# A change to a kernel

A Trainium2 kernel in raw Bass. Each change is traced through the code before it is run; then its result is given, and at the end why.

## The inputs

From the reference program:

~~~python
D_MODEL = 1024
BATCH = 1
SEQ = 512
DEPTH = 1
CHUNK = 64
MIX_WIDTH = D_MODEL
POOL_WIDTH = D_MODEL // 2
POOL_GROUPS = 4
POOL_GROUP_DIM = POOL_WIDTH // POOL_GROUPS
POOL_WINDOWS = (2, 4, 8, 16)
GDN_WIDTH = MIX_WIDTH - POOL_WIDTH
GDN_HEADS = 4
GDN_HEAD_DIM = GDN_WIDTH // GDN_HEADS
CONV_WIDTH = 4
D_FF = 4 * D_MODEL
EPS = 1e-6
IN_WIDTH = POOL_WIDTH + 4 * GDN_WIDTH + 2 * GDN_HEADS
DEPTH_2 = 2
N_MIXERS = 2
NEG_INF = -1e30
FORCE_SCORE = 1e9
N_HEADS = 16
HEAD_DIM = 64
N_KV_GROUPS = 4
HEADS_PER_GROUP = N_HEADS // N_KV_GROUPS
ATTN_WIDTH = N_HEADS * HEAD_DIM
KV_WIDTH = N_KV_GROUPS * HEAD_DIM
CMP_BLOCK = 32
CMP_STRIDE = 16
CMP_HIDDEN = 256
SEL_BLOCK = 64
SEL_TOPK = 16
WINDOW = 512
Q_BLOCK = 64
NSA_IN = ATTN_WIDTH + 6 * KV_WIDTH + 3 * N_HEADS + ATTN_WIDTH
SSM_WIDTH = D_MODEL
SSM_GROUP = 16
SSM_GROUPS = SSM_WIDTH // SSM_GROUP
SSM_STATE = 64
SCAN_CHUNK = 128
DT_MIN = 1e-3
DT_MAX = 1e-1
_drawn_inputs = setup_inputs
def setup_inputs(seed=0):
    out = dict(first_inputs(seed))
    for name, value in second_inputs(seed + 1).items():
        if name != "x":
            out[name + "_2"] = value
    return out
def setup_inputs(seed=0):
    import zlib
    import numpy as np
    out = dict(_drawn_inputs(seed))
    spreads = {}
    factors = {'norm_mix': 3.092,
     'gdn_norm': 7.112,
     'norm_mlp': 3.416,
     'l0_norm_2': 7.109,
     'l0_cmp_k_pe_2': 8.0,
     'l0_cmp_v_pe_2': 34.094,
     'l1_norm_2': 27.38,
     'l1_log_dt_2': 83.176,
     'l1_lambda_re_2': 200.0,
     'l1_lambda_im_2': 70.744,
     'l1_b_re_2': 139.92,
     'l1_b_im_2': 133.24,
     'l1_c_re_2': 130.688,
     'l1_c_im_2': 111.784,
     'final_norm_2': 23.804}
    for name, (base, spread) in spreads.items():
        noise = np.random.default_rng([zlib.crc32(name.encode()), seed]).standard_normal(out[name].shape)
        drawn = base * np.exp(spread * noise) if base else spread * noise
        out[name] = __import__('jax').numpy.asarray(drawn.astype(out[name].dtype))
    for name, factor in factors.items():
        out[name] = (out[name] * factor).astype(out[name].dtype)
    return out
~~~

## The kernel

This version passes the check below. Parts that the changes do not touch are left out, as marked.

~~~python
import numpy as np
import concourse.bass as bass
from concourse import mybir
from contextlib import ExitStack
STOP = 99
D = 1024
T = 512
KT = D // 128
TT = T // 128
EPS = 1e-6
NEG = -1e30
NHG = 4
CH = 64
NCH = T // CH
FT = 4 * D // 128
PAD = 16
PW = T + PAD
CONV = 4
NH = 16
NG = 4
DH = 64
CMPB, CMPS = 32, 16
NCMP = (T - CMPB) // CMPS + 1
SG = 64
SC = 16
SP = 64
FR = 8
NC8 = T // FR
NPAIR = SG // 2
SLOTS = dict(inp=20, out=8, up0=16, down0=16, up1=16, down1=16, nsa=16, val=4, zed=8, nout=8, sin=16, glu=16, sout=8)
TILES = dict(inp=20, out=8, up0=16, down0=8, up1=16, down1=8, nsa=16, val=4, zed=8, nout=8, sin=16, glu=16, sout=8)
def bases(counts):
    at, out = 0, {}
    for name, n in counts.items():
        out[name] = at
        at += n
    return out, at
SLOT0, NSLOT = bases(SLOTS)
TILE0, NTILE = bases(TILES)
_mid = round((2 * np.pi - 6.28125) * 2.0 ** 21) / 2.0 ** 21
TWO_PI = [6.28125, _mid, 2 * np.pi - 6.28125 - _mid]
PI32 = float(np.nextafter(np.float32(np.pi), np.float32(0)))
ROUND = 1.5 * 2.0 ** 23
CONST_W = dict(ident=128, ones=128, cumsum=128, block=128, half=256, maskneg=128, neg16=128,
               low32=128, low64=128, dist=512, cdist=TT * NCMP, cmask=TT * NCMP, slope=NH,
               invcount=4 * PAD)
CONST_AT, NCONST = bases(CONST_W)
PARAM_W = dict(norm_mix=8, norm_mlp=8, norm_final=8, l0_norm=8, l1_norm=8, final_norm=8,
               conv=12 * CONV, pool_scale=4, gdn_norm=1, a_log=16, dt_bias=16, kpe=CMPB // 2, vpe=CMPB // 2,
               d_skip=8, log_dt=NPAIR, lre=NPAIR, lim=NPAIR)
PARAM_AT, NPARAM = bases(PARAM_W)
def build(nc, A, scratch, out_dram):
    f32 = mybir.dt.float32
    ALU = mybir.AluOpType
    ACT = mybir.ActivationFunctionType
    AX = mybir.AxisListType
    i32 = mybir.dt.int32
    ctx = ExitStack()
    with ctx:
        def sb(name, shape):
            return ctx.enter_context(nc.sbuf_tensor(name, shape, f32))
        def sem(name):
            return ctx.enter_context(nc.semaphore(name))
        f32r = mybir.dt.float32r
        plan = [nc.sbuf_base + -nc.sbuf_base % 64]
        def place(name, shape, dtype=f32, over=None, at=0):
            size = 4 * int(np.prod(shape[1:]))
            if over is None:
                start = plan[0]
                plan[0] += size + -size % 64
            else:
                start = PLACE[over] + at
            PLACE[name] = start
            return nc.alloc_sbuf_tensor_at(name, shape, dtype, offset=start)
        PLACE = {}
        KB = 1024
        hT = place("hT", [128, KT, T])
        uT = place("uT", [128, KT, T])
        mixT = place("mixT", [128, KT, T])
        uH = place("uH", [128, KT, T], f32r, over="uT")
        uL = place("uL", [128, KT, T], f32r, over="mixT")
        RING_FF = 4
        RING = 4
# ... lines 84 to 87 left out
        bigB = place("bigB", [128, 16384])
        ffH = place("ffH", [128, FT // 2, T], f32r, over="bigA")
        ffL = place("ffL", [128, FT // 2, T], f32r, over="bigA", at=32 * KB)
        mH = place("mH", [128, KT, T], f32r, over="bigB")
        mL = place("mL", [128, KT, T], f32r, over="bigB", at=32 * KB)
# ... lines 93 to 99 left out
        ps = ctx.enter_context(nc.psum_tensor("ps", [128, 8, 512], f32))
        def const(name):
            a = CONST_AT[name]
            return consts[:, a:a + CONST_W[name]]
        def param(name):
            a = PARAM_AT[name]
            return params[:, a:a + PARAM_W[name]]
        def view(t, at, *dims):
            n = int(np.prod(dims))
            v = t[:, at:at + n]
            if len(dims) == 2:
                return v.rearrange("p (a b) -> p a b", b=dims[1])
            if len(dims) == 3:
                return v.rearrange("p (a b c) -> p a b c", b=dims[1], c=dims[2])
            return v
        uflat = uT[:, :, :].rearrange("p a b -> p (a b)")
        ident, ones = const("ident"), const("ones")
        projT = view(bigA, 0, 20, PW)
        qkvT = view(bigA, 20 * PW, 12, T)
        GA = TT * NHG * 128
# ... lines 120 to 124 left out
        A4T, Rr = urr
        kcT, val, AT, A8, Yy, Bm32, Bm64, aS = kbe, vb, Xx, Aa, A2, A2T, A4, A2
        gB = Mm
        abS = small[:, 0:32].rearrange("p (t c) -> p t c", c=8)
        w_ab = small[:, 32:96]
        gx, ga, ge, gl, gg, bta, gc, eg, ekd, beg = (small[:, 96 + 16 * i:112 + 16 * i] for i in range(10))
        nalog = small[:, 256:272]
        egl = small[:, 272:304]
        Sst = view(mixT[:, :, :].rearrange("p a b -> p (a b)"), 4 * T, 2, 512)
        vnew = mixT[:, 6, :]
        l2n = mixT[:, 4:6, :]
        sq_qk = view(bigB, 12288, 8, T)
        gdnO = view(uflat, 0, NHG, T)
        w_pool = view(bigB, 0, 4, 128)
        ptmp = [bigB[:, 1024:1024 + PW], bigB[:, 2048:2048 + PW]]
        pooled = view(bigB, 4096, 4, T)
        eps_ap, one_ap, zero_ap = small[:, 304:305], small[:, 305:306], small[:, 307:308]
# ... lines 142 to 163 left out
        UNITS = [(t, half, qt) for t in range(KT) for half in range(2) for qt in range(TT)]
# ... lines 165 to 173 left out
        BWT = [view(bigB, 4096 * i, NPAIR, 128) for i in range(2)]
# ... lines 175 to 181 left out
        CA = [view(uflat, 0, NPAIR, 128), view(mixT[:, :, :].rearrange("p a b -> p (a b)"), 0, NPAIR, 128)]
# ... lines 183 to 224 left out
        tile_evicted = sem("tile_evicted")
        rms_sq, rms_sum, rms_std, rms_out = sem("rms_squares"), sem("rms_sum"), sem("rms_std"), sem("rms_out")
# ... lines 227 to 229 left out
        ab_ready, ab_copied = sem("ab_ready"), sem("ab_copied")
        pooled_done, pool_mm, pool_out = sem("pooled"), sem("pool_product"), sem("pool_out")
        conv_step, conv_silu = sem("conv_step"), sem("conv_silu")
        l2_sq, l2_sum, l2_std, l2_out = sem("l2_squares"), sem("l2_sum"), sem("l2_std"), sem("l2_out")
        gate_a, gate_b = sem("gate_scalar_engine"), sem("gate_vector_engine")
        gate_mm = sem("gate_cumsum")
        row_mm, row_dec, row_exp, dec_exp = sem("row_sums"), sem("row_masked"), sem("row_exp"), sem("decay_ready")
# ... lines 237 to 242 left out
        m_lead, m_split = sem("mixed_lead"), sem("mixed_split")
        out_done = sem("out_written")
        LIM = {1: 40, 2: 40, 3: 40, 4: 184, 5: 256}.get(STOP, 2 * NSLOT)
        block = ctx.enter_context(nc.Block())
        ROUNDS = ["attn", "attnT", "ktok", "vtok", "gram", "AT", "A2", "A2T", "R2", "A4", "A4T", "R4",
                  "A8", "R8", "X32", "Y32", "R32", "X64", "Y64", "R64", "val", "kcT"]
        def hd(x, tt, h):
            return x[:, tt, h * 128:(h + 1) * 128]
        @block.sync
        def _(sp):
            for j in range(RING):
                sp.dma_start(raw[:, j, :], A["wstream"][j]).then_inc(half_loaded[j], 16)
            with sp.Fori(1, LIM // RING) as m:
                for j in range(RING):
                    sp.wait_ge(half_split, m * RING + j - RING + 1)
                    sp.dma_start(raw[:, j, :], A["wstream"][m * RING + j]).then_inc(half_loaded[j], 16)
            if STOP < 99:
                for q in (s_wab, s_wpool, s_param, s_const):
                    sp.wait_ge(q, 16)
        @block.tensor
        def _(pe):
            u_parts = (uH, uL)
            def rms_pe(n):
                for k in range(KT):
                    pe.wait_ge(rms_sq, n * KT + k + 1)
                    i = pe.matmul(ps[:, 4, :], ones, uT[:, k, :], start=k == 0, stop=k == KT - 1)
                i.then_inc(rms_sum, 1)
            def product(out, left, right, first, last):
                (lh, ll), (rh, rl) = left, right
                pe.matmul(out, lh, rh, start=first, stop=False)
                pe.matmul(out, lh, rl, start=False, stop=False)
                return pe.matmul(out, ll, rh, start=False, stop=last)
            def half_slot(out, n, j, right, first, last, ready=None):
                pe.wait_ge(half_split, n + 1)
                for k in range(4):
                    if ready is not None:
                        pe.wait_ge(ready[0], ready[1] + k + 1)
                    i = product(out, (wh[:, j, k * 128:(k + 1) * 128], wl[:, j, k * 128:(k + 1) * 128]),
                                right(k), first and k == 0, last and k == 3)
                i.then_inc(half_used, 1)
            def tile_group(name, m, x, first=False, ready=None):
                for t in range(4):
                    if not first:
                        pe.wait_ge(tile_evicted, m * 4 + TILE0[name] + t - 3)
                    for h in range(2):
                        half_slot(ps[:, t, :], m * 8 + 2 * SLOT0[name] + 2 * t + h, (2 * t + h) % RING,
                                  lambda k: (x[0][:, h * 4 + k, :], x[1][:, h * 4 + k, :]), h == 0, h == 1,
                                  (ready[0], ready[1] + 4 * h) if ready is not None and t == 0 else None)
            def linear(name, x=(uH, uL), first=False, ready=None):
                tile_group(name, 0, x, first=first, ready=ready)
                with pe.Fori(1, TILES[name] // 4) as m:
                    tile_group(name, m, x)
            pe.wait_ge(s_const, 16)
            rms_pe(0)
            linear("inp", first=True, ready=(rms_out, 0))
            if STOP <= 1:
                return
            pe.wait_ge(wab_split, 2)
            for tt in range(TT):
                for k in range(KT):
                    tok = slice(tt * 128, (tt + 1) * 128)
                    i = product(ps[:, 5, tt * 8:(tt + 1) * 8], (uH[:, k, tok], uL[:, k, tok]),
                                (wabH[:, k * 8:(k + 1) * 8], wabL[:, k * 8:(k + 1) * 8]), k == 0, k == KT - 1)
            i.then_inc(ab_ready, 1)
            pe.wait_ge(s_wpool, 16)
            for g in range(4):
                pe.wait_ge(pooled_done, g + 1)
                pe.wait_ge(tile_evicted, TILES["inp"])
                pe.matmul(ps[:, g, :], w_pool[:, g, :], pooled[:, g, :], start=True, stop=True).then_inc(pool_mm, 1)
            for i in range(8):
                pe.wait_ge(l2_sq, i + 1)
                if i < 1:
                    pe.wait_ge(ab_copied, 1)
                if i >= 2:
                    pe.wait_ge(l2_std, i - 1)
                pe.matmul(ps[:, 4 + i % 2, :], ones, sq_qk[:, i, :], start=True, stop=True).then_inc(l2_sum, 1)
            pe.wait_ge(gate_b, 2)
            pe.wait_ge(pool_out, 4)
            pe.matmul(ps[:, 0, 0:16], const("cumsum"), gg, start=True, stop=True)
            pe.matmul(ps[:, 0, 16:32], const("block"), gg, start=True, stop=True)
            for c in range(2):
                i = pe.matmul(ps[:, 0, 32 + 16 * c:48 + 16 * c], const("half")[:, 128 * c:128 * c + 128], gg,
                              start=True, stop=True)
            i.then_inc(gate_mm, 1)
            for tt in range(TT):
                if tt == 0:
                    pe.wait_ge(gate_b, 3)
                    pe.wait_ge(l2_std, 8)
                for h in range(NHG):
                    i = pe.matmul(ps[:, 4 + tt, h * 128:(h + 1) * 128], hd(gB, tt, h), const("cumsum"),
                                  start=True, stop=True)
                i.then_inc(row_mm, 1)
            if STOP <= 2:
                return
            def qk(i, tt, h):
                return qkvT[:, i * 4 + h, tt * 128:(tt + 1) * 128]
            def operands(name, tt, h):
# ... lines 340 to 361 left out
                    "kcT": lambda: (hd(kbe, tt, h), hd(Rr, tt, h)),
                }[name]()
            pe.wait_ge(l2_out, 8)
            pe.wait_ge(dec_exp, TT)
            pe.wait_ge(row_exp, TT)
            for r, name in enumerate(ROUNDS):
                for tt in range(TT):
# ... lines 369 to 382 left out
            for c in range(NCH):
                tt, half = c // 2, c % 2
                P = slice(64 * half, 64 * half + 64)
                S = Sst[:, c % 2, :]
# ... lines 387 to 468 left out
            for tt in range(TT):
                if tt >= 2:
                    pe.wait_ge(cs_x, tt - 1)
                for t in range(KT):
                    for half in range(2):
                        P = slice(64 * half, 64 * half + 64)
# ... lines 475 to 487 left out
            def scores(u):
                t, half, qt = UNITS[u]
                P = slice(64 * half, 64 * half + 64)
                W = (qt + 1) * 128
                if u >= 2:
                    pe.wait_ge(at_s, u - 1)
                for b in range(2):
                    i = pe.matmul(ps[:, u % 2 * 2 + b, 0:W], nsT[P, t, qt * 128:(qt + 1) * 128],
                                  nsT[P, 12 + 2 * b + t // 4, 0:W], start=True, stop=True)
                i.then_inc(at_qk, 1)
            def turn(u):
                t, half, qt = UNITS[u]
                pe.wait_ge(at_p, u + 1)
                if u >= 1:
                    pe.wait_ge(at_ev, u)
                for b in range(2):
                    for kt in range(qt + 1):
                        i = pe.transpose(ps[:, 4 + b, kt * 128:(kt + 1) * 128], prob[:, u % 3, b, kt * 128:(kt + 1) * 128], ident)
                i.then_inc(at_t, 1)
# ... lines 507 to 554 left out
            def lag_kernel(m):
                if m >= 2:
                    pe.wait_ge(k_ev, m - 1)
                for q in range(4):
                    for half in range(2):
                        pair = m * 4 + q
                        P = slice(64 * half, 64 * half + 64)
# ... lines 562 to 569 left out
            def chunk_outputs(m):
                if m >= 2:
                    pe.wait_ge(y_ev, m - 1)
                for q in range(8):
                    for half in range(2):
                        pair = m * 8 + q
                        g = 2 * pair + half
                        P = slice(64 * half, 64 * half + 64)
# ... lines 578 to 605 left out
        def _(act):
            count = [0]
            def own(i):
                count[0] += 1
                i.then_inc(acc_, 1)
                act.wait_ge(acc_, count[0])
# ... lines 612 to 614 left out
            act.dma_start(w_ab, A["w_ab"]).then_inc(s_wab, 16)
            act.dma_start(bigB[:, 0:512], A["w_pool"]).then_inc(s_wpool, 16)
            def rms_act(n):
                for k in range(KT):
                    act.activation(uT[:, k, :], hT[:, k, :], ACT.Square).then_inc(rms_sq, 1)
                act.wait_ge(rms_sum, n + 1)
                act.activation(rms[:, :], ps[:, 4, :], ACT.Sqrt, scale=1.0 / D, bias=eps_ap).then_inc(rms_std, 1)
            full = [0]
            def lead(dst):
                n = full[0]
                full[0] += 1
                act.wait_ge(x_full, n + 1)
                act.activation(dst, xs[:, n % 2, :], ACT.Copy).then_inc(x_lead, 1)
            act.wait_ge(s_x, 16)
            act.wait_ge(pads0, 3)
            rms_act(0)
            for k in range(KT):
                lead(uH[:, k, :])
            def evict(name, lo, hi, f):
                with act.Fori(lo // 4, hi // 4) as m:
                    for j in range(4):
                        act.wait_ge(half_used, m * 8 + 2 * SLOT0[name] + 2 * j + 2)
                        f(m * 4 + j, ps[:, j, :]).then_inc(tile_evicted, 1)
            def silu_convolved(lo):
                with act.Fori(lo, lo + 4) as n:
                    act.wait_ge(conv_step, n * 4 + 4)
                    act.activation(qkvT[:, n, :], qkvT[:, n, :], ACT.Silu).then_inc(conv_silu, 1)
                    if lo < 8:
                        act.wait_ge(conv_silu, n + 1)
                        act.activation(sq_qk[:, n, :], qkvT[:, n, :], ACT.Square).then_inc(l2_sq, 1)
            evict("inp", 0, 12, lambda n, p: act.activation(projT[:, n, PAD:PW], p, ACT.Copy))
            silu_convolved(0)
            evict("inp", 12, 16, lambda n, p: act.activation(projT[:, n, PAD:PW], p, ACT.Copy))
            silu_convolved(4)
            evict("inp", 16, 20, lambda n, p: act.activation(projT[:, n, PAD:PW], p, ACT.Silu))
            silu_convolved(8)
            for g in range(4):
                act.wait_ge(pool_mm, g + 1)
                act.activation(mixT[:, g, :], ps[:, g, :], ACT.Copy, scale=param("pool_scale")[:, g:g + 1]).then_inc(pool_out, 1)
            for i in range(8):
                act.wait_ge(l2_sum, i + 1)
                if i >= 2:
                    act.wait_ge(l2_out, i - 1)
                act.activation(l2n[:, i % 2, :], ps[:, 4 + i % 2, :], ACT.Sqrt, bias=eps_ap).then_inc(l2_std, 1)
            act.wait_ge(gate_b, 1)
            own(act.activation(ge, ga, ACT.Exp, scale=-1.0))
            act.activation(gl, ge, ACT.Ln, bias=one_ap).then_inc(gate_a, 1)
            act.activation(nalog, param("a_log"), ACT.Exp).then_inc(gate_a, 1)
            act.activation(bta.rearrange("p (t h) -> p t h", h=4), abS[:, :, 4:8], ACT.Sigmoid).then_inc(gate_a, 1)
            act.wait_ge(gate_b, 4)
            act.activation(eg, ps[:, 0, 0:16], ACT.Exp).then_inc(gate_a, 1)
            act.activation(egl, ps[:, 0, 32:64], ACT.Exp).then_inc(gate_a, 1)
            act.activation(ekd, gl, ACT.Exp).then_inc(gate_a, 1)
            for tt in range(TT):
                act.wait_ge(row_dec, tt + 1)
                for h in range(NHG):
                    i = act.activation(hd(dec, tt, h), hd(dec, tt, h), ACT.Exp, bias=gc[:, tt * 4 + h:tt * 4 + h + 1])
                i.then_inc(dec_exp, 1)
            for tt in range(TT):
                act.wait_ge(row_mm, tt + 1)
                act.activation(A4T[:, tt, :], ps[:, 4 + tt, :], ACT.Exp).then_inc(row_exp, 1)
            act.wait_ge(rnd_ev, 4 * (ROUNDS.index("gram") + 1))
            act.wait_ge(pool_out, 4)
            for g in range(4):
                act.activation(mH[:, g, :], mixT[:, g, :], ACT.Copy).then_inc(m_lead, 1)
            if STOP <= 3:
                return
            for c in range(NCH):
                act.wait_ge(sc_o, c + 1)
                src = ps[:, 5 + 2 * (c % 2), 0:NHG * CH].rearrange("p (h c) -> p h c", c=CH)
                act.activation(gdnO[:, :, c * CH:(c + 1) * CH], src, ACT.Copy).then_inc(sc_oe, 1)
            act.wait_ge(sc_oe, NCH)
            sq = urr[1].rearrange("p a b -> p (a b)")
            for h in range(NHG):
                act.activation(sq[:, h * T:(h + 1) * T], gdnO[:, h, :], ACT.Square).then_inc(go_sq, 1)
            for h in range(NHG):
                act.wait_ge(go_sum, h + 1)
                act.activation(qkvT[:, h, :], ps[:, 4 + h, :], ACT.Sqrt, scale=1.0 / 128, bias=eps_ap).then_inc(go_std, 1)
            for h in range(NHG):
                lead(mH[:, 4 + h, :])
            act.wait_ge(tile_evicted, TILE0["out"] + 8)
            rms_act(1)
            for x, n in enumerate("kv"):
# ... lines 698 to 702 left out
            for part in range(2):
                name = f"up{part}"
                if part:
                    act.wait_ge(tile_evicted, TILE0[name])
                with act.Fori(0, FT // 8) as m:
                    for j in range(4):
                        act.wait_ge(half_used, m * 8 + 2 * SLOT0[name] + 2 * j + 2)
                        act.activation(relu[:, j, :], ps[:, j, :], ACT.Relu).then_inc(tile_evicted, 1)
                        act.wait_ge(tile_evicted, m * 4 + TILE0[name] + j + 1)
                        act.wait_ge(ff_room, m * 4 + part * FT // 2 + j + 1)
                        act.activation(squared[:, j, :], relu[:, j, :], ACT.Square).then_inc(ff_sq, 1)
# ... lines 714 to 750 left out
            for n in range(len(UNITS) + 2):
                if n < len(UNITS):
                    t, half, qt = UNITS[n]
                    W = (qt + 1) * 128
# ... lines 755 to 759 left out
                if n >= 2:
                    u = n - 2
                    W = (UNITS[u][2] + 1) * 128
# ... lines 763 to 784 left out
            def store_b(c):
                for ri in range(2):
                    for q in range(2):
                        act.wait_ge(bt_mm, c * 4 + ri * 2 + q + 1)
                        act.activation(BWT[ri].rearrange("p g c -> p (g c)")[:, (c * 8 + q * 4) * 128:(c * 8 + q * 4 + 4) * 128],
                                       ps[:, 4 + q, :], ACT.Copy).then_inc(bt_ev, 1)
# ... lines 791 to 810 left out
            def store_kernel(m):
                act.wait_ge(k_mm, m + 1)
                n = m % 4
                act.activation(Kl[:, n * 8:n * 8 + 8, :].rearrange("p (q h) c -> p h q c", h=2),
                               ps[0:SC, m % 2 * 2:m % 2 * 2 + 2, :].rearrange("p h (q c) -> p h q c", c=128),
                               ACT.Copy).then_inc(k_ev, 1)
            def fill_lags(part):
                act.wait_ge(k_ev, (part + 1) * 4)
                for j in range(FR):
                    act.dma_start(Tm[112 - 16 * j:128 - 16 * j, :, 16 * j:128], Kl[:, :, 0:128 - 16 * j]).then_inc(t_in, 16)
            def store_y(part):
                for m in range(2 * part, 2 * part + 2):
                    act.wait_ge(y_mm, m + 1)
                    act.activation(uc[:, m * 16:m * 16 + 16, :].rearrange("p (q h) c -> p h q c", h=2),
                                   ps[:, 4 + m % 2 * 2:6 + m % 2 * 2, :].rearrange("p h (q c) -> p h q c", c=NC8),
                                   ACT.Copy).then_inc(y_ev, 1)
                act.wait_ge(y_ev, 2 * part + 2)
                act.dma_start(scratch["y"][part], uc[:, part * 32:part * 32 + 32, :]).then_inc(y_stored, 16)
            def load_y(part):
                act.wait_ge(y_stored, 16 * part + 16)
                by_group = scratch["y"][part].rearrange("(j c) (t g) n -> g c t j n", c=SC, g=8)
                for g in range(8):
                    for t in range(4):
                        act.dma_start(yF[16 * g:16 * g + 16, 4 * part + t, :].rearrange("p (j n) -> p j n", n=NC8),
                                      by_group[g, :, t]).then_inc(y_in, 16)
            def gelu(part):
                for k in range(4 * part, 4 * part + 4):
                    act.wait_ge(y_d, k + 1)
                    act.activation(yD[:, k, :], yD[:, k, :], ACT.Gelu_apprx_tanh).then_inc(y_act, 1)
                    act.wait_ge(y_act, k + 1)
                    act.activation(uH[:, k, :], yD[:, k, :], ACT.Copy).then_inc(y_lead, 1)
# ... lines 842 to 857 left out
            with act.Fori(0, 4) as m:
                for x in range(2):
                    act.wait_ge(half_used, m * 8 + 2 * SLOT0["glu"] + 4 * x + 4)
                    act.wait_ge(tile_evicted, m * 4 + TILE0["glu"] + 2 * x - 2)
                    act.activation(sg[:, x, :], ps[:, 2 * x + 1, :], ACT.Sigmoid).then_inc(glu_s, 1)
                for x in range(2):
                    act.wait_ge(glu_m, m * 2 + x + 1)
                    act.activation(mH[:, m * 2 + x, :], gprod[:, x, :], ACT.Copy).then_inc(glu_lead, 1)
            act.wait_ge(tile_evicted, NTILE)
            rms_act(5)
            act.wait_ge(rms_out, 6 * KT)
            act.dma_start(out_dram, hT[:, :, :]).then_inc(out_done, 16)
            act.wait_ge(out_done, 16)
        @block.gpsimd
        def _(pool):
            def split_weights(lo, hi):
                hi = min(hi, LIM)
                if hi <= lo:
                    return
                with pool.Fori(lo // RING, hi // RING) as m:
                    for j in range(RING):
                        pool.wait_ge(half_loaded[j], m * 16 + 16)
                        if lo:
                            pool.wait_ge(half_used, m * RING + j - RING + 1)
                        pool.tensor_tensor(wh[:, j, :], raw[:, j, :], zero_ap.to_broadcast([128, 512]), ALU.add).then_inc(half_lead, 1)
                        pool.wait_ge(half_lead, m * RING + j + 1)
                        pool.tensor_tensor(wl[:, j, :], raw[:, j, :], wh[:, j, :].bitcast(f32), ALU.subtract).then_inc(half_split, 1)
            pool.memset(projT[:, :, 0:PAD], 0.0).then_inc(pads0, 1)
            pool.memset(eps_ap, EPS).then_inc(pads0, 1)
            pool.memset(one_ap, 1.0).then_inc(pads0, 1)
            pool.memset(zero_ap, 0.0).then_inc(pads0, 1)
            pool.wait_ge(pads0, 4)
            def split_small(loaded, done, w, parts):
                pool.wait_ge(loaded, 16)
                pool.tensor_copy(parts[0][:, :], w).then_inc(done, 1)
                pool.wait_ge(done, 1)
                pool.tensor_tensor(parts[1][:, :], w, parts[0][:, :].bitcast(f32), ALU.subtract).then_inc(done, 1)
            split_weights(0, RING)
            split_weights(RING, 2 * 12)
            split_small(s_wab, wab_split, w_ab, (wabH, wabL))
            split_weights(2 * 12, 2 * SLOT0["out"] + RING)
            for g in range(4):
                pool.wait_ge(m_lead, g + 1)
                if g == 0:
                    pool.wait_ge(rnd_ev, 4 * (ROUNDS.index("A8") + 1))
                pool.tensor_tensor(mL[:, g, :], mixT[:, g, :], mH[:, g, :].bitcast(f32), ALU.subtract).then_inc(m_split, 1)
            split_weights(2 * SLOT0["out"] + RING, 2 * SLOT0["nsa"])
            split_small(s_wgate, wgate_split, w_gate, (wgH, wgL))
            split_weights(2 * SLOT0["nsa"], 2 * SLOT0["nout"] + RING)
# ... lines 907 to 916 left out
            pool.wait_ge(tables, 1)
            pool.wait_ge(half_used, 2 * SLOT0["glu"])
            for c in range(4):
                gs = slice(16 + c * 4, 20 + c * 4)
# ... lines 921 to 935 left out
        def _(dve):
            count = [0]
            def own(i):
                count[0] += 1
                i.then_inc(dvc, 1)
                dve.wait_ge(dvc, count[0])
            full, split = [0], [0]
            def rest(dst, leading):
                n = split[0]
                split[0] += 1
                dve.wait_ge(x_lead, n + 1)
                return dve.tensor_tensor(dst, xs[:, n % 2, :], leading.bitcast(f32), ALU.subtract)
            def rms_dve(n, weight, dst):
                dve.wait_ge(rms_std, n + 1)
                own(dve.reciprocal(rms[:, :], rms[:, :]))
                for k in range(KT + 1):
                    if k < KT:
# ... lines 953 to 959 left out
                        else:
                            dve.scalar_tensor_tensor(dst[:, k, :], hT[:, k, :], param(weight)[:, k:k + 1], rms[:, :],
                                                     ALU.mult, ALU.mult).then_inc(rms_out, 1)
                    if k and dst is None:
                        rest(uL[:, k - 1, :], uH[:, k - 1, :]).then_inc(rms_out, 1)
            def residual(name):
                with dve.Fori(0, 2) as m:
                    for j in range(4):
                        per = 2 * SLOTS[name] // TILES[name]
                        dve.wait_ge(half_used, (m * 4 + j + 1) * per + 2 * SLOT0[name])
                        dve.tensor_tensor(hT[:, m * 4 + j, :], hT[:, m * 4 + j, :], ps[:, j, :], ALU.add).then_inc(tile_evicted, 1)
            dve.wait_ge(s_param, 16)
            dve.wait_ge(s_x, 16)
# ... lines 973 to 976 left out
            for g in range(4):
                dve.wait_ge(tile_evicted, g + 1)
                w, src = 1, projT[:, g, :]
                for d in range(g + 1):
# ... lines 981 to 986 left out
                i = dve.tensor_tensor(pooled[:, g, :], mean[:, PAD:PW], projT[:, g, PAD:PW], ALU.subtract)
                i.then_inc(pooled_done, 1)
                dve.wait_ge(pooled_done, g + 1)
            cw = param("conv")
            with dve.Fori(0, 12) as n:
                dve.wait_ge(tile_evicted, n + 5)
                x = projT[:, n + 4, :]
                y = qkvT[:, n, :]
                dve.tensor_scalar(y, projT[:, n + 4, PAD - 3:PW - 3], cw[:, bass.ds(n * CONV, 1)], None, ALU.mult).then_inc(conv_step, 1)
                for i in range(1, CONV):
                    dve.wait_ge(conv_step, n * 4 + i)
                    dve.scalar_tensor_tensor(y, projT[:, n + 4, PAD - 3 + i:PW - 3 + i], cw[:, bass.ds(n * CONV + i, 1)], y,
                                             ALU.mult, ALU.add).then_inc(conv_step, 1)
            dve.wait_ge(ab_ready, 1)
            dve.tensor_copy(abS.rearrange("p t c -> p (t c)"), ps[:, 5, 0:32]).then_inc(ab_copied, 1)
            dve.wait_ge(ab_copied, 1)
            own(dve.tensor_tensor(gx.rearrange("p (t h) -> p t h", h=4), abS[:, :, 0:4],
                                  param("dt_bias").rearrange("p (t h) -> p t h", h=4), ALU.add))
            own(dve.tensor_scalar(gg, gx, -1.0, None, ALU.mult))
            dve.tensor_tensor(ga, gx, gg, ALU.max).then_inc(gate_b, 1)
            for i in range(8):
                dve.wait_ge(l2_std, i + 1)
                own(dve.reciprocal(l2n[:, i % 2, :], l2n[:, i % 2, :]))
                dve.scalar_tensor_tensor(qkvT[:, i, :], qkvT[:, i, :], 128 ** -0.5 if i < 4 else 1.0, l2n[:, i % 2, :],
                                         ALU.mult, ALU.mult).then_inc(l2_out, 1)
            dve.wait_ge(gate_a, 3)
            own(dve.scalar_tensor_tensor(gx, gx, 0.0, gl, ALU.max, ALU.add))
            dve.scalar_tensor_tensor(gg, gx, -1.0, nalog, ALU.mult, ALU.mult).then_inc(gate_b, 1)
            dve.wait_ge(gate_b, 2)
            dve.wait_ge(pool_mm, 4)
            dve.tensor_copy(gB.rearrange("p t (h c) -> p (t h) c", c=128),
                            gg.unsqueeze(2).to_broadcast([128, 16, 128])).then_inc(gate_b, 1)
            dve.wait_ge(gate_mm, 1)
            own(dve.tensor_copy(gc, ps[:, 0, 0:16]))
            dve.tensor_tensor(gl, ps[:, 0, 16:32], gc, ALU.subtract).then_inc(gate_b, 1)
            dve.wait_ge(gate_a, 4)
            own(dve.tensor_tensor(beg, bta, eg, ALU.mult))
            mneg = const("maskneg").unsqueeze(1).to_broadcast([128, 4, 128])
            for tt in range(TT):
                dve.wait_ge(row_mm, tt + 1)
                dve.scalar_tensor_tensor(dec[:, tt, :].rearrange("p (h c) -> p h c", c=128),
                                         ps[:, 4 + tt, :].rearrange("p (h c) -> p h c", c=128), -1.0, mneg,
                                         ALU.mult, ALU.add).then_inc(row_dec, 1)
            if STOP <= 2:
                return
            dve.wait_ge(dec_exp, TT)
            dve.wait_ge(gate_a, 6)
            def masked(dst, tt, mask):
                return dve.tensor_tensor(dst[:, tt, :].rearrange("p (h c) -> p h c", c=128),
                                         Mm[:, tt, :].rearrange("p (h c) -> p h c", c=128),
                                         const(mask).unsqueeze(1).to_broadcast([128, 4, 128]), ALU.mult)
# ... lines 1038 to 1041 left out
                    def by_head(dst, scalars):
                        for h in range(NHG):
                            i = dve.tensor_scalar(hd(dst, tt, h), p[:, h * 128:(h + 1) * 128],
                                                  scalars[:, tt * 4 + h:tt * 4 + h + 1], None, ALU.mult)
                        return i
# ... lines 1047 to 1090 left out
            for c in range(NCH):
                tt, half = c // 2, c % 2
                P = slice(64 * half, 64 * half + 64)
# ... lines 1094 to 1137 left out
            for x, name in enumerate(("kpe", "vpe")):
                for g in range(NG):
                    for par in range(2):
                        P = slice(64 * par, 64 * par + 64)
# ... lines 1142 to 1154 left out
            def wide(x):
                return x.unsqueeze(2).to_broadcast([128, NH, NCMP])
# ... lines 1157 to 1174 left out
            def shift(u):
                t, half, qt = UNITS[u]
                W = (qt + 1) * 128
# ... lines 1178 to 1189 left out
            def weigh(u):
                t, half, qt = UNITS[u]
                W = (qt + 1) * 128
                dve.wait_ge(at_e, u + 1)
                own(dve.reciprocal(asum[:, u % 3, :], asum[:, u % 3, :]))
                own(dve.tensor_tensor(asum[:, u % 3, :], asum[:, u % 3, :], gate[:, qt, 1:3, half * 8 + t], ALU.mult))
                for b in range(2):
                    i = dve.tensor_scalar(prob[:, u % 3, b, 0:W], prob[:, u % 3, b, 0:W], asum[:, u % 3, b:b + 1], None, ALU.mult)
                i.then_inc(at_p, 1)
            def finish(t):
                dve.wait_ge(at_v, 8 * (t + 1))
                if t >= 2:
                    dve.wait_ge(at_o, t - 1)
                dve.tensor_tensor(xs[:, t % 2, :], ps[:, 6 + t % 2, :], zsT[:, t, :], ALU.mult).then_inc(x_full, 1)
            def finish_rest(t):
                rest(uL[:, t, :], uH[:, t, :]).then_inc(at_o, 1)
# ... lines 1206 to 1232 left out
            def cmul(o_re, o_im, a_re, a_im, b_re, b_im, ta, tb, last=None):
                own(dve.tensor_tensor(ta, a_re, b_re, ALU.mult))
                own(dve.tensor_tensor(tb, a_im, b_im, ALU.mult))
                own(dve.tensor_tensor(o_re, ta, tb, ALU.subtract))
                own(dve.tensor_tensor(ta, a_re, b_im, ALU.mult))
                own(dve.tensor_tensor(tb, a_im, b_re, ALU.mult))
                i = dve.tensor_tensor(o_im, ta, tb, ALU.add)
                if last is None:
                    own(i)
                return i
# ... lines 1243 to 1282 left out
            def powers_of_b(c):
                gs = slice(c * 8, c * 8 + 8)
                bb = [bc[q][:, gs, :].unsqueeze(2).to_broadcast([128, 8, FR, SC]) for q in range(2)]
                pp = [p[:, 0:FR, gs].rearrange("p k g -> p g k").unsqueeze(3).to_broadcast([128, 8, FR, SC]) for p in (Pr, Pi)]
                if c:
                    dve.wait_ge(bt_mm, 4 * c)
                o = [x.rearrange("p (g j c) -> p g j c", g=8, j=FR) for x in baS]
                tv = [x.rearrange("p (g j c) -> p g j c", g=8, j=FR) for x in tmpS]
                i = cmul(o[0], o[1], pp[0], pp[1], bb[0], bb[1], *tv, last=True)
                i.then_inc(ba_done, 1)
                dve.wait_ge(ba_done, c + 1)
# ... lines 1294 to 1399 left out
def slots(w):
    k, m = w.shape
    return w.reshape(k // 128, 128, m // 128, 128).transpose(2, 1, 0, 3).reshape(m // 128, 128, k)
def by_partition(v):
    return v.reshape(-1, 128).T
def tall(w):
    return w.reshape(-1, 128, w.shape[1]).transpose(1, 0, 2).reshape(128, -1)
def lay_out(i):
# ... lines 1408 to 1440 left out
    t = dict(norm_mix=by_partition(i["norm_mix"]), norm_mlp=by_partition(i["norm_mlp"]),
# ... lines 1442 to 1445 left out
             a_log=np.broadcast_to(np.tile(i["a_log"][0], TT), (128, 16)),
             dt_bias=np.broadcast_to(np.tile(i["dt_bias"][0], TT), (128, 16)),
# ... lines 1448 to 1453 left out
HEAD_ORDER = [(2 * gp + g2) * 4 + r for gp in range(2) for r in range(4) for g2 in range(2)]
HALF_ORDER = HEAD_ORDER[0::2] + HEAD_ORDER[1::2]
def kernel(**inputs):
# ... lines 1457 to 1460 left out
    A = {n: nc.dram_tensor(n, v.shape, mybir.dt.from_np(v.dtype), kind="ExternalInput").ap() for n, v in arrays.items()}
    out = nc.dram_tensor("out", (128, KT, T), mybir.dt.float32, kind="ExternalOutput").ap()
    scratch = {"u": nc.dram_tensor("u_scratch", (128, KT, T), mybir.dt.float32).ap(),
               "y": nc.dram_tensor("y_scratch", (2, 128, SG // 2, NC8), mybir.dt.float32).ap()}
# ... lines 1465 to 1469 left out
~~~

## The check

Each version is built for the chip and then run in the instruction-level simulator with its race detector on. The run must end, and the outputs must be finite and agree with the reference within bounds. A version can fail by a data race, a semaphore race, a deadlock, NaN or inf, wrong values, a read of memory that it has not written, or a refusal by the build. The simulator fills memory that was never written with NaN and refuses most reads of bytes that still belong to an earlier tile.

## Change 1, to the kernel above

~~~diff
--- before.py
+++ after.py
@@ -132,7 +132,8 @@
         egl = small[:, 272:304]
         Sst = view(mixT[:, :, :].rearrange("p a b -> p (a b)"), 4 * T, 2, 512)
         vnew = mixT[:, 6, :]
-        l2n = mixT[:, 4:6, :]
+        l2n = view(bigB, 10240, 2, T)
+        mixed = projT[:, 0:4, PAD:PW]
         sq_qk = view(bigB, 12288, 8, T)
         gdnO = view(uflat, 0, NHG, T)
         w_pool = view(bigB, 0, 4, 128)
@@ -294,9 +295,7 @@
                     tile_group(name, m, x)
             pe.wait_ge(s_const, 16)
             rms_pe(0)
-            linear("inp", first=True, ready=(rms_out, 0))
-            if STOP <= 1:
-                return
+            tile_group("inp", 0, u_parts, first=True, ready=(rms_out, 0))
             pe.wait_ge(wab_split, 2)
             for tt in range(TT):
                 for k in range(KT):
@@ -304,34 +303,42 @@
                     i = product(ps[:, 5, tt * 8:(tt + 1) * 8], (uH[:, k, tok], uL[:, k, tok]),
                                 (wabH[:, k * 8:(k + 1) * 8], wabL[:, k * 8:(k + 1) * 8]), k == 0, k == KT - 1)
             i.then_inc(ab_ready, 1)
+            def l2_sums(lo):
+                for i in range(lo, lo + 4):
+                    pe.wait_ge(l2_sq, i + 1)
+                    if i < 1:
+                        pe.wait_ge(ab_copied, 1)
+                    if i >= 2:
+                        pe.wait_ge(l2_std, i - 1)
+                    pe.matmul(ps[:, 4 + i % 2, :], ones, sq_qk[:, i, :], start=True, stop=True).then_inc(l2_sum, 1)
+            tile_group("inp", 1, u_parts)
+            tile_group("inp", 2, u_parts)
             pe.wait_ge(s_wpool, 16)
             for g in range(4):
                 pe.wait_ge(pooled_done, g + 1)
-                pe.wait_ge(tile_evicted, TILES["inp"])
-                pe.matmul(ps[:, g, :], w_pool[:, g, :], pooled[:, g, :], start=True, stop=True).then_inc(pool_mm, 1)
-            for i in range(8):
-                pe.wait_ge(l2_sq, i + 1)
-                if i < 1:
-                    pe.wait_ge(ab_copied, 1)
-                if i >= 2:
-                    pe.wait_ge(l2_std, i - 1)
-                pe.matmul(ps[:, 4 + i % 2, :], ones, sq_qk[:, i, :], start=True, stop=True).then_inc(l2_sum, 1)
+                if g >= 2:
+                    pe.wait_ge(pool_out, g - 1)
+                pe.matmul(ps[:, 6 + g % 2, :], w_pool[:, g, :], pooled[:, g, :], start=True, stop=True).then_inc(pool_mm, 1)
+            tile_group("inp", 3, u_parts)
+            l2_sums(0)
             pe.wait_ge(gate_b, 2)
             pe.wait_ge(pool_out, 4)
-            pe.matmul(ps[:, 0, 0:16], const("cumsum"), gg, start=True, stop=True)
-            pe.matmul(ps[:, 0, 16:32], const("block"), gg, start=True, stop=True)
+            pe.matmul(ps[:, 6, 0:16], const("cumsum"), gg, start=True, stop=True)
+            pe.matmul(ps[:, 6, 16:32], const("block"), gg, start=True, stop=True)
             for c in range(2):
-                i = pe.matmul(ps[:, 0, 32 + 16 * c:48 + 16 * c], const("half")[:, 128 * c:128 * c + 128], gg,
+                i = pe.matmul(ps[:, 6, 32 + 16 * c:48 + 16 * c], const("half")[:, 128 * c:128 * c + 128], gg,
                               start=True, stop=True)
             i.then_inc(gate_mm, 1)
+            tile_group("inp", 4, u_parts)
             for tt in range(TT):
                 if tt == 0:
                     pe.wait_ge(gate_b, 3)
-                    pe.wait_ge(l2_std, 8)
+                pe.wait_ge(tile_evicted, 17 + tt)
                 for h in range(NHG):
-                    i = pe.matmul(ps[:, 4 + tt, h * 128:(h + 1) * 128], hd(gB, tt, h), const("cumsum"),
+                    i = pe.matmul(ps[:, tt, h * 128:(h + 1) * 128], hd(gB, tt, h), const("cumsum"),
                                   start=True, stop=True)
                 i.then_inc(row_mm, 1)
+            l2_sums(4)
             if STOP <= 2:
                 return
             def qk(i, tt, h):
@@ -362,6 +369,8 @@
                     "kcT": lambda: (hd(kbe, tt, h), hd(Rr, tt, h)),
                 }[name]()
             pe.wait_ge(l2_out, 8)
+            pe.wait_ge(gate_a, 5)
+            pe.wait_ge(gate_b, 4)
             pe.wait_ge(dec_exp, TT)
             pe.wait_ge(row_exp, TT)
             for r, name in enumerate(ROUNDS):
@@ -644,26 +653,28 @@
                         act.activation(sq_qk[:, n, :], qkvT[:, n, :], ACT.Square).then_inc(l2_sq, 1)
             evict("inp", 0, 12, lambda n, p: act.activation(projT[:, n, PAD:PW], p, ACT.Copy))
             silu_convolved(0)
-            evict("inp", 12, 16, lambda n, p: act.activation(projT[:, n, PAD:PW], p, ACT.Copy))
-            silu_convolved(4)
-            evict("inp", 16, 20, lambda n, p: act.activation(projT[:, n, PAD:PW], p, ACT.Silu))
-            silu_convolved(8)
-            for g in range(4):
-                act.wait_ge(pool_mm, g + 1)
-                act.activation(mixT[:, g, :], ps[:, g, :], ACT.Copy, scale=param("pool_scale")[:, g:g + 1]).then_inc(pool_out, 1)
-            for i in range(8):
-                act.wait_ge(l2_sum, i + 1)
-                if i >= 2:
-                    act.wait_ge(l2_out, i - 1)
-                act.activation(l2n[:, i % 2, :], ps[:, 4 + i % 2, :], ACT.Sqrt, bias=eps_ap).then_inc(l2_std, 1)
             act.wait_ge(gate_b, 1)
             own(act.activation(ge, ga, ACT.Exp, scale=-1.0))
             act.activation(gl, ge, ACT.Ln, bias=one_ap).then_inc(gate_a, 1)
             act.activation(nalog, param("a_log"), ACT.Exp).then_inc(gate_a, 1)
             act.activation(bta.rearrange("p (t h) -> p t h", h=4), abS[:, :, 4:8], ACT.Sigmoid).then_inc(gate_a, 1)
+            for g in range(4):
+                act.wait_ge(pool_mm, g + 1)
+                act.activation(mixed[:, g, :], ps[:, 6 + g % 2, :], ACT.Copy, scale=param("pool_scale")[:, g:g + 1]).then_inc(pool_out, 1)
+            def l2_norms(lo):
+                for i in range(lo, lo + 4):
+                    act.wait_ge(l2_sum, i + 1)
+                    if i >= 2:
+                        act.wait_ge(l2_out, i - 1)
+                    act.activation(l2n[:, i % 2, :], ps[:, 4 + i % 2, :], ACT.Sqrt, bias=eps_ap).then_inc(l2_std, 1)
+            evict("inp", 12, 16, lambda n, p: act.activation(projT[:, n, PAD:PW], p, ACT.Copy))
+            silu_convolved(4)
+            l2_norms(0)
+            evict("inp", 16, 20, lambda n, p: act.activation(projT[:, n, PAD:PW], p, ACT.Silu))
+            silu_convolved(8)
             act.wait_ge(gate_b, 4)
-            act.activation(eg, ps[:, 0, 0:16], ACT.Exp).then_inc(gate_a, 1)
-            act.activation(egl, ps[:, 0, 32:64], ACT.Exp).then_inc(gate_a, 1)
+            act.activation(eg, ps[:, 6, 0:16], ACT.Exp).then_inc(gate_a, 1)
+            act.activation(egl, ps[:, 6, 32:64], ACT.Exp).then_inc(gate_a, 1)
             act.activation(ekd, gl, ACT.Exp).then_inc(gate_a, 1)
             for tt in range(TT):
                 act.wait_ge(row_dec, tt + 1)
@@ -672,11 +683,12 @@
                 i.then_inc(dec_exp, 1)
             for tt in range(TT):
                 act.wait_ge(row_mm, tt + 1)
-                act.activation(A4T[:, tt, :], ps[:, 4 + tt, :], ACT.Exp).then_inc(row_exp, 1)
+                act.activation(A4T[:, tt, :], ps[:, tt, :], ACT.Exp).then_inc(row_exp, 1)
+            l2_norms(4)
             act.wait_ge(rnd_ev, 4 * (ROUNDS.index("gram") + 1))
             act.wait_ge(pool_out, 4)
             for g in range(4):
-                act.activation(mH[:, g, :], mixT[:, g, :], ACT.Copy).then_inc(m_lead, 1)
+                act.activation(mH[:, g, :], mixed[:, g, :], ACT.Copy).then_inc(m_lead, 1)
             if STOP <= 3:
                 return
             for c in range(NCH):
@@ -893,14 +905,13 @@
                 pool.wait_ge(done, 1)
                 pool.tensor_tensor(parts[1][:, :], w, parts[0][:, :].bitcast(f32), ALU.subtract).then_inc(done, 1)
             split_weights(0, RING)
-            split_weights(RING, 2 * 12)
             split_small(s_wab, wab_split, w_ab, (wabH, wabL))
-            split_weights(2 * 12, 2 * SLOT0["out"] + RING)
+            split_weights(RING, 2 * SLOT0["out"] + RING)
             for g in range(4):
                 pool.wait_ge(m_lead, g + 1)
                 if g == 0:
                     pool.wait_ge(rnd_ev, 4 * (ROUNDS.index("A8") + 1))
-                pool.tensor_tensor(mL[:, g, :], mixT[:, g, :], mH[:, g, :].bitcast(f32), ALU.subtract).then_inc(m_split, 1)
+                pool.tensor_tensor(mL[:, g, :], mixed[:, g, :], mH[:, g, :].bitcast(f32), ALU.subtract).then_inc(m_split, 1)
             split_weights(2 * SLOT0["out"] + RING, 2 * SLOT0["nsa"])
             split_small(s_wgate, wgate_split, w_gate, (wgH, wgL))
             split_weights(2 * SLOT0["nsa"], 2 * SLOT0["nout"] + RING)
@@ -987,16 +998,6 @@
                 i = dve.tensor_tensor(pooled[:, g, :], mean[:, PAD:PW], projT[:, g, PAD:PW], ALU.subtract)
                 i.then_inc(pooled_done, 1)
                 dve.wait_ge(pooled_done, g + 1)
-            cw = param("conv")
-            with dve.Fori(0, 12) as n:
-                dve.wait_ge(tile_evicted, n + 5)
-                x = projT[:, n + 4, :]
-                y = qkvT[:, n, :]
-                dve.tensor_scalar(y, projT[:, n + 4, PAD - 3:PW - 3], cw[:, bass.ds(n * CONV, 1)], None, ALU.mult).then_inc(conv_step, 1)
-                for i in range(1, CONV):
-                    dve.wait_ge(conv_step, n * 4 + i)
-                    dve.scalar_tensor_tensor(y, projT[:, n + 4, PAD - 3 + i:PW - 3 + i], cw[:, bass.ds(n * CONV + i, 1)], y,
-                                             ALU.mult, ALU.add).then_inc(conv_step, 1)
             dve.wait_ge(ab_ready, 1)
             dve.tensor_copy(abS.rearrange("p t c -> p (t c)"), ps[:, 5, 0:32]).then_inc(ab_copied, 1)
             dve.wait_ge(ab_copied, 1)
@@ -1004,11 +1005,24 @@
                                   param("dt_bias").rearrange("p (t h) -> p t h", h=4), ALU.add))
             own(dve.tensor_scalar(gg, gx, -1.0, None, ALU.mult))
             dve.tensor_tensor(ga, gx, gg, ALU.max).then_inc(gate_b, 1)
-            for i in range(8):
-                dve.wait_ge(l2_std, i + 1)
-                own(dve.reciprocal(l2n[:, i % 2, :], l2n[:, i % 2, :]))
-                dve.scalar_tensor_tensor(qkvT[:, i, :], qkvT[:, i, :], 128 ** -0.5 if i < 4 else 1.0, l2n[:, i % 2, :],
-                                         ALU.mult, ALU.mult).then_inc(l2_out, 1)
+            cw = param("conv")
+            def convolve(lo, hi):
+                with dve.Fori(lo, hi) as n:
+                    dve.wait_ge(tile_evicted, n + 5)
+                    x = projT[:, n + 4, :]
+                    y = qkvT[:, n, :]
+                    dve.tensor_scalar(y, projT[:, n + 4, PAD - 3:PW - 3], cw[:, bass.ds(n * CONV, 1)], None, ALU.mult).then_inc(conv_step, 1)
+                    for i in range(1, CONV):
+                        dve.wait_ge(conv_step, n * 4 + i)
+                        dve.scalar_tensor_tensor(y, projT[:, n + 4, PAD - 3 + i:PW - 3 + i], cw[:, bass.ds(n * CONV + i, 1)], y,
+                                                 ALU.mult, ALU.add).then_inc(conv_step, 1)
+            def normalise(lo):
+                for i in range(lo, lo + 4):
+                    dve.wait_ge(l2_std, i + 1)
+                    own(dve.reciprocal(l2n[:, i % 2, :], l2n[:, i % 2, :]))
+                    dve.scalar_tensor_tensor(qkvT[:, i, :], qkvT[:, i, :], 128 ** -0.5 if i < 4 else 1.0, l2n[:, i % 2, :],
+                                             ALU.mult, ALU.mult).then_inc(l2_out, 1)
+            convolve(0, 8)
             dve.wait_ge(gate_a, 3)
             own(dve.scalar_tensor_tensor(gx, gx, 0.0, gl, ALU.max, ALU.add))
             dve.scalar_tensor_tensor(gg, gx, -1.0, nalog, ALU.mult, ALU.mult).then_inc(gate_b, 1)
@@ -1016,17 +1030,20 @@
             dve.wait_ge(pool_mm, 4)
             dve.tensor_copy(gB.rearrange("p t (h c) -> p (t h) c", c=128),
                             gg.unsqueeze(2).to_broadcast([128, 16, 128])).then_inc(gate_b, 1)
+            normalise(0)
             dve.wait_ge(gate_mm, 1)
-            own(dve.tensor_copy(gc, ps[:, 0, 0:16]))
-            dve.tensor_tensor(gl, ps[:, 0, 16:32], gc, ALU.subtract).then_inc(gate_b, 1)
+            own(dve.tensor_copy(gc, ps[:, 6, 0:16]))
+            dve.tensor_tensor(gl, ps[:, 6, 16:32], gc, ALU.subtract).then_inc(gate_b, 1)
+            convolve(8, 12)
             dve.wait_ge(gate_a, 4)
             own(dve.tensor_tensor(beg, bta, eg, ALU.mult))
             mneg = const("maskneg").unsqueeze(1).to_broadcast([128, 4, 128])
             for tt in range(TT):
                 dve.wait_ge(row_mm, tt + 1)
                 dve.scalar_tensor_tensor(dec[:, tt, :].rearrange("p (h c) -> p h c", c=128),
-                                         ps[:, 4 + tt, :].rearrange("p (h c) -> p h c", c=128), -1.0, mneg,
+                                         ps[:, tt, :].rearrange("p (h c) -> p h c", c=128), -1.0, mneg,
                                          ALU.mult, ALU.add).then_inc(row_dec, 1)
+            normalise(4)
             if STOP <= 2:
                 return
             dve.wait_ge(dec_exp, TT)
~~~

### Trace

1. Hunks in order.
 - Views: `l2n` moves from `mixT[:, 4:6, :]` to bigB elements 10240..11263. A new `mixed` names `projT[:, 0:4, PAD:PW]`.
 - PE: `linear("inp")` becomes five `tile_group` calls, with ab products after group 0, pool products (banks 6/7) after group 2, `l2_sums(0)` and gate products (bank 6) after group 3, and row sums (banks 0..3) plus `l2_sums(4)` after group 4.
 - PE before the rounds: new waits `gate_a` 5 and `gate_b` 4.
 - ACT: gate exponentials and pool eviction move before tiles 12..15; the norms split in two; gate reads use bank 6 and row reads use bank `tt`; `mH` comes from `mixed`.
 - gpsimd: `split_small` for wab moves from after 24 halves to after 4; `mL` reads `mixed`.
 - DVE: ab and gate start before the convolutions; `convolve(0, 8)`, `normalise(0)`, `convolve(8, 12)`, `normalise(4)`; banks 6 and `tt`.

2. Why the views move. `uL` is placed `over="mixT"` and `uH` over `uT`. PE now reads both through group 4, after the pool products are evicted. Would a write still land in `uL`? Pool eviction writes `mixed` in bigA and the square roots write bigB. `Sst` and `vnew` in mixT belong to the later scan. Printed early writes to mixT are gone.

3. Overwriting `projT[:, 0:4]`. ACT writes `mixed[:, g, :]` after `act.wait_ge(pool_mm, g + 1)`; PE issued that product after `pe.wait_ge(pooled_done, g + 1)`; the DVE subtract that raises it is the last reader of `projT[:, g]`. For g=0 and g=3 the chain is the same. The pads, columns 0..15, are untouched. Convolution reads only `projT[:, n + 4]`, tiles 4..15. The first read of `mixed` by `mH` follows `pool_out` 4, and `mL` follows `m_lead` g+1.

4. Bytes of `l2n`. Printed bigB users in this phase are `w_pool` 0..511, `ptmp` 1024..1551 and 2048..2575, `pooled` 4096..6143, and `sq_qk` 12288..16383. None meets 10240..11263. The views `Mm` (so `gB`), `dec`, `kbe` and others are defined in the omitted lines 120 to 124. `gB` is now written while `sq_qk` and perhaps `l2n` are live, and `dec` before `l2_sums(4)` has finished. Whether they share bytes cannot be read here. `mH` tiles 0..3 (bigB 0..2047) wait for "gram", and `mL` tiles 0..3 (8192..10239) wait for "A8"; both fit round buffers lying below 10240, but this is only a hint.

5. `A4T` and `Rr` come from `urr`, also unseen. If `A4T` lay in uT, its write would need all inp products finished. ACT writes it after `row_mm`, which PE raises after group 4, and the Trainium skill's TensorE page states that matmuls complete in program order. That holds even in the worst placement.

6. Deadlock, PE side against ACT. Groups 0..2 wait at most for `tile_evicted` 8 (m=2, t=3 gives 8); ACT evicts 0..11 straight away. The ab product needs `wab_split` 2: gpsimd splits halves 0..3, then wab after its DMA, then halves from 4 on. PE group 0 needs halves 0..7; gpsimd reaches 4..7 without waiting for the ab product, since its only PE wait is `half_used` m*4+j-3. No circle.

7. DVE pools tiles 0..3 at `tile_evicted` 1..4, then waits for `ab_ready`, which precedes group 1 on PE. It raises `gate_b` 1 and runs n=0..7, waiting for `tile_evicted` 5..12. ACT's `silu_convolved(0)` needs `conv_step` 4, 8, 12, 16, all produced there. ACT then meets `gate_b` 1 and raises `gate_a` 1..3.

8. Pool products: g=0 and 1 are free to start in banks 6 and 7; g=2 waits for `pool_out` 1 and g=3 for 2. ACT evicts them after `gate_a` 3, whose own prerequisite is met. Group 3 waits for `tile_evicted` 9..12, already due. ACT evicts tiles 12..15 to reach 16, and `silu_convolved(4)` wants `conv_step` 32, reached by n=7 before DVE's `gate_a` wait.

9. First half norm. PE i=0: `l2_sq` 1 and `ab_copied` 1; i=2 waits for `l2_std` 1, i=3 for 2. ACT i=2 waits for `l2_out` 1. DVE reaches `normalise(0)` after `gate_a` 3, `gate_b` 2 and `pool_mm` 4, none depending on a norm. Progress holds. `l2n[:, 0]` is rewritten at i=2 only after DVE consumed i=0.

10. Gate and second half. PE gate products wait for `gate_b` 2 and `pool_out` 4, raising `gate_mm`. DVE raises `gate_b` 4 and then convolves n=8..11 at `tile_evicted` 13..16, before it asks for `gate_a` 4. ACT needs tiles 16..19, then `conv_step` 36..48, then `gate_b` 4. Group 4 waits for `tile_evicted` 13..16, available before ACT's `l2_norms(0)`. The suspected ring ACT silu(8) to DVE convolve to ACT `gate_a` 4 is cut because convolve comes first on DVE.

11. Row sums. PE tt=0 waits for `tile_evicted` 17, tt=3 for 20: exactly the eviction of banks 0..3. DVE reads bank tt after `row_mm`; ACT reads the same bank only after all four `row_dec` waits in its `dec` loop, so the two readers never meet on a bank. That matters, since the Trainium skill's PSUM page says even two reads collide. `l2_sums(4)`: i=4 waits for `l2_std` 3, i=5 for 4, i=6 for 5, i=7 for 6. ACT gets to `l2_norms(4)` after row exponentials; i=4 waits for `l2_out` 3, already due; DVE serves `normalise(4)` after its rows. The second half drains.

12. Bank 6. Last pool read ends at `pool_out` 4. Gate products fill columns 0..63; DVE copies after `gate_mm`, ACT reads after `gate_b` 4. The next overwrite is a round; the reads are covered by the new `pe.wait_ge(gate_b, 4)` and `pe.wait_ge(gate_a, 5)`. Counts on `gate_a`: gl, nalog, bta, eg, egl, so 5 covers both ACT reads. Banks 4 and 5 are covered by `l2_out` 8, banks 0..3 by `dec_exp` and `row_exp`.

13. Bank 5 and bank 4. Bank 5 holds ab until `ab_copied`; PE waits for it at i=0, ahead of i=1's bank 5 write. Bank 4's rms read precedes the leads that feed the inp products. Each new product has `start=True, stop=True` or the old product chain, so stale written-bits do not add in.

14. Small vectors. `gx`, `gg`, `ga` are ready before `gate_b` 1; `gl` is read by DVE after `gate_a` 3, rewritten before `gate_b` 4, and read by ACT for `ekd` afterwards. Final `gg` is guarded by `gate_b` 2 for PE and DVE alike. `params` reads on ACT follow DVE's `s_param` wait through `pooled_done` or `gate_b`. Each semaphore here still has one incrementing engine.

15. Later life of `mixed`. gpsimd reads it after round "A8". An unseen round buffer at bigA 0..2111 written before then would spoil it; lines 120 to 124 hide that. `wabH` and `wabL` placement is hidden as well, and they are now written earlier. No printed line shows a conflict. Operands stay legal: gpsimd touches SBUF only, and the `mixed` slice is a plain stride-528 pattern.

16. Weighing. No printed step gives a hang, a bank conflict or an unordered access. The riskiest new access is `mixed` over projT tiles 0..3, closed for its earlier readers by `pe.wait_ge(pooled_done, g + 1)`; its later overlap with round buffers, and that of `l2n`, stays open only through omitted lines. If one existed, a data race or wrong values would come first. The forecast is a pass.

Verdict before the run: it passes the check (chance of passing: 75 in 100).

### Result

The version passed the check.

## Why change 1 passed

A near version read memory that it had not written, or went out of bounds:

~~~text
RuntimeError: Attempt to read data for sbuf tensor uL_53 (id: 10) accessed memory that's potentially conflicting with
  - mixT_51 (line 74, 
~~~

From that version to this one:

~~~diff
--- before.py
+++ after.py
@@ -133,5 +133,6 @@
         Sst = view(mixT[:, :, :].rearrange("p a b -> p (a b)"), 4 * T, 2, 512)
         vnew = mixT[:, 6, :]
-        l2n = mixT[:, 4:6, :]
+        l2n = view(bigB, 10240, 2, T)
+        mixed = projT[:, 0:4, PAD:PW]
         sq_qk = view(bigB, 12288, 8, T)
         gdnO = view(uflat, 0, NHG, T)
@@ -660,5 +661,5 @@
             for g in range(4):
                 act.wait_ge(pool_mm, g + 1)
-                act.activation(mixT[:, g, :], ps[:, 6 + g % 2, :], ACT.Copy, scale=param("pool_scale")[:, g:g + 1]).then_inc(pool_out, 1)
+                act.activation(mixed[:, g, :], ps[:, 6 + g % 2, :], ACT.Copy, scale=param("pool_scale")[:, g:g + 1]).then_inc(pool_out, 1)
             def l2_norms(lo):
                 for i in range(lo, lo + 4):
@@ -688,5 +689,5 @@
             act.wait_ge(pool_out, 4)
             for g in range(4):
-                act.activation(mH[:, g, :], mixT[:, g, :], ACT.Copy).then_inc(m_lead, 1)
+                act.activation(mH[:, g, :], mixed[:, g, :], ACT.Copy).then_inc(m_lead, 1)
             if STOP <= 3:
                 return
@@ -911,5 +912,5 @@
                 if g == 0:
                     pool.wait_ge(rnd_ev, 4 * (ROUNDS.index("A8") + 1))
-                pool.tensor_tensor(mL[:, g, :], mixT[:, g, :], mH[:, g, :].bitcast(f32), ALU.subtract).then_inc(m_split, 1)
+                pool.tensor_tensor(mL[:, g, :], mixed[:, g, :], mH[:, g, :].bitcast(f32), ALU.subtract).then_inc(m_split, 1)
             split_weights(2 * SLOT0["out"] + RING, 2 * SLOT0["nsa"])
             split_small(s_wgate, wgate_split, w_gate, (wgH, wgL))
@@ -1034,7 +1035,7 @@
             own(dve.tensor_copy(gc, ps[:, 6, 0:16]))
             dve.tensor_tensor(gl, ps[:, 6, 16:32], gc, ALU.subtract).then_inc(gate_b, 1)
+            convolve(8, 12)
             dve.wait_ge(gate_a, 4)
             own(dve.tensor_tensor(beg, bta, eg, ALU.mult))
-            convolve(8, 12)
             mneg = const("maskneg").unsqueeze(1).to_broadcast([128, 4, 128])
             for tt in range(TT):
~~~

The easiest place to break is the uL operand. `uL` is placed `over="mixT"`, and this change puts work between the inp tile groups that used to follow the last of them. Pool eviction now runs after `pool_mm`, raised between groups 2 and 3, and `l2_norms(0)` comes before ACT evicts tiles 16..19. PE still reads `uH` and `uL` in group 3 and group 4.

The near version kept `mixT[:, g, :]` as the eviction target and `l2n = mixT[:, 4:6, :]`. Its message is a refused read of tensor `uL_53` whose bytes conflict with `mixT_51`. The message names no instruction, but the order of the code does: PE waits for `pool_out` 2 before its last pool product, so the pool eviction has overwritten mixT 0 and 1 before group 3 reads `uL`. The square roots into `l2n` wait for `l2_sum`, which PE raises only after group 3, so they would spoil group 4 at the earliest. The last hunk mends a second fault that this message does not report: with `convolve(8, 12)` after `dve.wait_ge(gate_a, 4)`, DVE waits for ACT's `eg`, and ACT waits in `silu_convolved(8)` for `conv_step` 36.

Here `mixed = projT[:, 0:4, PAD:PW]` and `l2n = view(bigB, 10240, 2, T)` keep those writes off mixT, and `mH` and `mL` read `mixed`. projT tiles 0..3 are free by then: each eviction waits for `pool_mm` g + 1, which follows `pooled_done` g + 1, after the last DVE read of that tile. The rule comes from the placement in the code and from the message: bytes under a live alias must not be written while PE has reads left. In the earlier kernel, the evictions followed all inp products.

The trace in hindsight. The forecast was right. Step 2 met the reported fault: it asked whether a write still lands in `uL` and closed on the new views. Step 3 closed the reuse of projT. Step 10 was needed as well: the ring that it found cut by `convolve(8, 12)` coming first is closed in the near version.

Step 5 is false in "That holds even in the worst placement". `A4T` is written after `row_mm`, which comes after group 4, so an overlap with uT would be safe. `l2_sums(4)` still reads `sq_qk` tiles 4..7 after `row_mm`, so that order would not cover an overlap with `sq_qk`.

Steps 4, 5 and 15 rest on left-out placements. The pass settles their doubts about `gB`, `dec`, `A4T`, `wabH` and the round buffers for the simulator only; a chip was not run.

To carry over. When work is moved between matmul groups that share an operand, list every tensor placed over that operand's bytes and check that no write through an alias comes before the last group's reads.
